# A change to a kernel

A Trainium2 kernel in raw Bass. Each change is traced through the code before it is run; then its result is given, and at the end why.

## The inputs

From the reference program:

~~~python
D_MODEL = 1024
BATCH = 1
SEQ = 1024
DEPTH = 2
D_MIX = 2 * D_MODEL
N_GROUPS = 4
GROUP_W = D_MIX // N_GROUPS
HEAD_DIM = 64
N_HEADS = GROUP_W // HEAD_DIM
EPS = 1e-6
GLA_DK = HEAD_DIM // 2
GLA_DV = HEAD_DIM
GLA_RANK = 16
GLA_NORMALIZER = 16.0
GLA_CHUNK = 64
Q_BLOCK = 128
MLA_Q_RANK = D_MODEL // 4
MLA_KV_RANK = D_MODEL // 8
MLA_NOPE = HEAD_DIM
MLA_ROPE = HEAD_DIM // 2
MLA_V = HEAD_DIM
ROPE_THETA = 10000.0
LRU_BLOCKS = N_HEADS
LRU_BW = GROUP_W // LRU_BLOCKS
CONV_W = 4
LRU_C = 8.0
IN_SIZES = (
    D_MIX,
    N_HEADS * GLA_DK, N_HEADS * GLA_DK,
    N_HEADS * GLA_DV, GLA_RANK,
    GROUP_W, GROUP_W, GROUP_W, N_HEADS,
    MLA_Q_RANK, MLA_KV_RANK, MLA_ROPE,
    GROUP_W,
)
D_IN = sum(IN_SIZES)
kernel_name = "hymba_style_gla_fox_mla_rglru"
~~~

The reference program's inputs, by name, type and shape:

~~~text
x: float32 [1, 1024, 1024]
positions: int32 [1, 1024]
norm_g: float32 [2, 1024]
w_in: float32 [2, 1024, 5560]
w_out: float32 [2, 2048, 1024]
gla_w_up: float32 [2, 16, 256]
gla_b_up: float32 [2, 256]
gla_g_out: float32 [2, 64]
fox_b_f: float32 [2, 8]
fox_g_q: float32 [2, 64]
fox_g_k: float32 [2, 64]
mla_g_cq: float32 [2, 256]
mla_w_uq: float32 [2, 256, 768]
mla_g_ckv: float32 [2, 128]
mla_w_ukv: float32 [2, 128, 1024]
mla_g_q: float32 [2, 96]
mla_g_k: float32 [2, 96]
lru_conv_w: float32 [2, 4, 512]
lru_conv_b: float32 [2, 512]
lru_w_r: float32 [2, 8, 64, 64]
lru_b_r: float32 [2, 512]
lru_w_i: float32 [2, 8, 64, 64]
lru_b_i: float32 [2, 512]
lru_lam: float32 [2, 512]
~~~

## The kernel

This version passes the check below. Parts that the changes do not touch are left out, as marked.

~~~python
from contextlib import ExitStack
import numpy as np
import concourse.bass as bass
from concourse import mybir
ALU = mybir.AluOpType
ACT = mybir.ActivationFunctionType
F32 = mybir.dt.float32
F32R = mybir.dt.float32r
BF16 = mybir.dt.bfloat16
I32 = mybir.dt.int32
AX_X = mybir.AxisListType.X
P = 128
# ... lines 13 to 20 left out
HH = 4
# ... lines 22 to 26 left out
LEVELS = 7
Q_RANK, KV_RANK, ROPE = D_MODEL // 4, D_MODEL // 8, HEAD // 2
# ... lines 29 to 31 left out
NEG, KEEP = -1e30, 3e38
IN_SIZES = (D_MIX, 256, 256, 512, RANK, 512, 512, 512, HEADS, Q_RANK, KV_RANK, ROPE, GROUP_W)
COL = np.concatenate([[0], np.cumsum(IN_SIZES)]).tolist()
# ... lines 35 to 43 left out
A_QT, A_KT = 0, 8192
A_Y_HI0, A_SMALL, A_TOK = 75840, 85056, 90432
A_FV, A_FQ, A_FK = 49216, 73792, 82240
A_NORM = 73792
class Signal:
    def __init__(self, k, name, n):
        self.sem = k.sem(name)
        self.base = k.spent.get(name, 0)
        k.spent[name] = self.base + n
    def at(self, n):
        return self.base + n
class Chain:
    def __init__(self, eng, sem):
        self.eng, self.sem, self.n = eng, sem, 0
    def __call__(self, ins):
        self.n += 1
        ins.then_inc(self.sem, 1)
        self.eng.wait_ge(self.sem, self.n)
        return ins
class Trunk:
    def __init__(self, nc, dram, out, ctx):
        self.nc, self.dram, self.out, self.ctx = nc, dram, out, ctx
        self.sems, self.spent, self.named = {}, {}, {}
        self.h_hi = self.at("h_hi", H_HI, [P, KT, SEQ], F32R)
        self.h_lo = self.at("h_lo", H_LO, [P, KT, SEQ], F32R)
        c = CONST
# ... lines 70 to 76 stand in the diff
        self.cum = self.at("fox_cum", c + 3072, [P, TT, HEADS])
        self.f_tok = self.at("fox_f", c + 3328, [P, TT, HEADS])
        self.rope_gain = self.at("mla_rope_gain", c + 3584, [P, 2, ROPE])
        self.fox_gain = [self.at(f"fox_{x}_gain", c + 3840 + 32 * i, [FOX_D, 1]) for i, x in enumerate("qk")]
        self.mla_gain = [self.at(f"mla_{x}_gain", c + 3904 + 32 * i, [MLA_D, 1]) for i, x in enumerate("qk")]
        self.eps = self.at("eps", c + 3968, [P, 1])
        self.ss = self.at("norm_ss", c + 4000, [P, TT])
        self.rstd = self.at("norm_rstd", c + 4032, [P, TT])
        self.max_rows = self.at("max_rows", c + 4064, [P, HH])
        self.w_raw = [self.at(f"w_raw{i}", W_SET[i], [P, KT * CHUNK_MAX]) for i in range(2)]
        self.w_hi = [self.at(f"w_hi{i}", W_SET[i] + SET, [P, KT * CHUNK_MAX], F32R) for i in range(2)]
        self.w_lo = [self.at(f"w_lo{i}", W_SET[i] + 2 * SET, [P, KT * CHUNK_MAX], F32R) for i in range(2)]
        self.chunks, self.chunk_of, self.units, self.unit_of = [], {}, [], {}
        self.ring, self.turn, self.holder = (0, 1, 2, 3), 0, {}
        self.w_landed = [self.sem(f"w_landed{i}") for i in range(2)]
        self.w_rounded, self.w_split = self.sem("w_rounded"), self.sem("w_split")
        self.unit_done = self.sem("unit_done")
        self.evac_sem = {"act": self.sem("act_evac"), "dve": self.sem("dve_evac")}
        self.x_in = [self.sem(f"x_in{t}") for t in range(TT)]
        self.x_stored = [self.sem(f"x_stored{t}") for t in range(TT)]
        self.rows_read = 0
        self.psum = ctx.enter_context(nc.psum_tensor("psum", [P, 8, BANK], F32))
    def at(self, name, offset, shape, dt=F32):
        self.named[name] = self.named.get(name, 0) + 1
        name += f"_{self.named[name]}" if self.named[name] > 1 else ""
        return self.nc.alloc_sbuf_tensor_at(name, shape, dt, offset=BASE + offset)
# ... lines 103 to 109 left out
        before = [j for j, c in enumerate(self.chunks) if c["set"] == which]
# ... lines 111 to 113 left out
    def add_unit(self, layer, name, part, by):
# ... lines 115 to 117 left out
        nth = 1 + sum(1 for unit in self.units if unit[2] == by)
# ... lines 119 to 161 left out
    def split_done(self, eng, layer, name):
        eng.wait_ge(self.w_split, self.chunk_of[layer, name] + 1)
# ... lines 164 to 166 left out
        before = self.units[u][5]
# ... lines 168 to 195 left out
    def wait_unit(self, eng, layer, name, *part):
        eng.wait_ge(self.unit_done, self.u(layer, name, *part) + 1)
# ... lines 198 to 201 left out
    def evacuated(self, eng, layer, name, *part):
        by, nth = self.units[self.u(layer, name, *part)][2:4]
        eng.wait_ge(self.evac_sem[by], nth)
C_PARTS = [(m, n) for m in range(2) for n in range(2)]
OUT_GROUPS = [(h, n) for h in range(2) for n in range(2)]
def plan_norm_units(k, layer):
    k.add_chunk(layer, "v1", "T", C_AV, CHUNK, 0)
    k.add_chunk(layer, "v2", "T", C_AV + CHUNK, CHUNK_MAX, 1)
# ... lines 210 to 215 left out
def plan_layer(k, layer):
# ... lines 217 to 247 left out
    chunk("fq1", "T", C_BQ + HALF_W, HALF_W, 0)
    chunk("fk1", "T", C_BK + HALF_W, HALF_W, 1)
    chunk("fv1", "T", C_BV + HALF_W, HALF_W + HEADS, 0)
# ... lines 251 to 255 left out
    chunk("fq0", "T", C_BQ, HALF_W, 0)
    chunk("fk0", "T", C_BK, HALF_W, 1)
    k.add_chunk(layer, "fv0", "T", C_BV, HALF_W, 0)
# ... lines 259 to 263 left out
    chunk("lat1", "T", C_CQ, Q_RANK, 0)
    chunk("lat2", "T", C_CKV, KV_RANK + ROPE, 1)
# ... lines 266 to 271 left out
class Norm:
    BANKS = (4, 6)
    def __init__(self, k, layer, rows):
# ... lines 275 to 278 left out
        self.loaded = Signal(k, "gain_loaded", 16)
        self.rstd_ready, self.normed = Signal(k, "norm_rstd", TT), Signal(k, "normed", TT)
        self.turned, self.hi_done, self.lo_done = (Signal(k, n, 2 * TT) for n in ("norm_turned", "h_hi_done", "h_lo_done"))
    def load(self, sp):
        sp.dma_start(self.gain[:, :], bcast_rows(self.k.dram["norm_g"][self.layer], P)).then_inc(self.loaded.sem, 16)
    def wait_row(self, eng, t):
        k = self.k
        if self.layer == 0:
            eng.wait_ge(k.x_in[t], 16)
        else:
            k.evacuated(eng, self.layer - 1, "outC1", t)
# ... lines 290 to 295 left out
    def scale(self, dve, t):
        k = self.k
        if t == 0:
            dve.wait_ge(self.loaded.sem, self.loaded.at(16))
# ... lines 300 to 316 left out
    def at(self, t, j):
        return slice(None), slice(4 * j, 4 * j + 4), slice(t * P, (t + 1) * P)
# ... lines 319 to 338 left out
class Out:
    def __init__(self, k, layer, name, y, hi, rows):
        self.k, self.layer, self.name, self.hi, self.rows = k, layer, name, hi, rows
        self.y = [(tile, k.area(f"{name}_y_lo{i}", a, [P, n, SEQ], F32R), n) for i, (tile, a, n) in enumerate(y)]
        self.lo_of = [(lo, c) for _, lo, n in self.y for c in range(n)]
        self.nth = k.rows_read
        k.rows_read += 1
        self.y_hi, self.y_lo = Signal(k, "y_hi", 2), Signal(k, "y_lo", 2)
# ... lines 347 to 352 left out
    def row_stored(self, eng, t):
        eng.wait_ge(self.k.x_stored[t], 16 * (self.nth + 1))
# ... lines 355 to 358 left out
    def round(self, act, h):
        at = slice(h * BANK, (h + 1) * BANK)
        c = 0
        for y, _, n in self.y:
# ... lines 363 to 365 left out
    def rest(self, eng, h):
        at = slice(h * BANK, (h + 1) * BANK)
        eng.wait_ge(self.y_hi.sem, self.y_hi.at(h + 1))
        c = 0
        for y, lo, n in self.y:
            last = eng.tensor_tensor(lo[:, :, at], y[:, :, at], self.hi[h][:, c:c + n, :].bitcast(F32),
# ... lines 372 to 383 left out
    def part(self, pe, i, h, n, x):
# ... lines 385 to 390 left out
        for c in range(CT):
            if i == 1:
                lo, at = self.lo_of[c]
                y = lo[:, at, (4 * h + x) * P:(4 * h + x + 1) * P]
# ... lines 395 to 422 left out
        at = self.rows[t][:, n * BANK:(n + 1) * BANK]
        dve.tensor_tensor(at, at, ps, ALU.add).then_inc(k.evac_sem["dve"], 1)
class Gla:
# ... lines 426 to 433 left out
    def __init__(self, k, layer):
# ... lines 435 to 458 left out
        self.masks = k.area("gla_masks", s + 3872, [P, LEVELS, HALF], I32)
# ... lines 460 to 466 left out
        (self.loaded, self.masks_loaded, self.a_turned, self.a_copied, self.z_done, self.z_biased, self.logs, self.exponents,
         self.decays, self.products, self.scored, self.masked, self.chunk_ends, self.k_end_turned, self.k_end_copied,
         self.out_done, self.state_product, self.state_new, self.squares, self.mean, self.rstd_ready, self.normed,
         self.y_turned, self.y_ready, self.end_decays) = (Signal(k, name, count) for name, count in n.items())
    def load(self, sp):
        k, d = self.k, self.k.dram
        sp.dma_start(self.w_up[:, :], d["gla_w_up"][self.layer]).then_inc(self.loaded.sem, 16)
        sp.dma_start(self.head_mask[:, :], d["c_head_mask"]).then_inc(self.loaded.sem, 16)
        with k.nc.allow_non_contiguous_dma(reason="256 biases, 64 gains"):
            sp.dma_start(self.b_up[:, :], d["gla_b_up"][self.layer].rearrange("(g p) -> p g", p=P))\
              .then_inc(self.loaded.sem, 16)
            for i in range(P // HEAD):
                sp.dma_start(self.g_out[i * HEAD:(i + 1) * HEAD, :],
                             d["gla_g_out"][self.layer].rearrange("(p a) -> p a", a=1)).then_inc(self.loaded.sem, 16)
    def load_masks(self, sp):
        sp.wait_ge(self.a_turned.sem, self.a_turned.at(self.N16))
        sp.dma_start(self.masks[:, :, :], self.k.dram["c_masks"]).then_inc(self.masks_loaded.sem, 16)
# ... lines 484 to 508 left out
    def z(self, pe):
        pe.wait_ge(self.loaded.sem, self.loaded.at(80))
# ... lines 511 to 517 left out
    def bias_z(self, dve):
        dve.wait_ge(self.loaded.sem, self.loaded.at(80))
# ... lines 520 to 543 left out
    def level_products(self, eng, c, level):
        e = self.halves(self.E[:, c % 2, level - 1, :, :], level)
        q, kk = (self.halves(x[:, :, self.tok(c)], level) for x in (self.qT, self.kT))
        eng.tensor_tensor(e[:, :, :, 0, :], kk[:, :, :, 0, :], e[:, :, :, 0, :], ALU.mult)
        ql = self.ql[:, level - 1, :, :].rearrange("p g (n b) -> p g n b", b=self.HALF >> (level - 1))
        return eng.tensor_tensor(ql, q[:, :, :, 1, :], e[:, :, :, 1, :], ALU.mult)
# ... lines 550 to 575 left out
        at = (P if b == 0 else 0) + self.HALF * x
# ... lines 577 to 601 left out
    def mask_batch(self, dve, c, b):
# ... lines 603 to 612 left out
        for x, level in enumerate(self.BATCHES[b]):
# ... lines 614 to 616 left out
            m = self.masks[:, level - 1, :].rearrange("p (n b) -> p n b", b=B).unsqueeze(1)\
# ... lines 618 to 660 left out
        at = self.E[:, c % 2, :LEVELS, :, :]
        act.activation(at, at, ACT.Exp, scale=1.0 / 16.0)
# ... lines 663 to 752 left out
        at = self.sg[:, ct, n * BANK:(n + 1) * BANK]
        dve.scalar_tensor_tensor(out=at, in0=self.k.psum[:, self.B_Y + u % 4, :], scalar=self.g_out[:, 0:1], in1=at,
                                 op0=ALU.mult, op1=ALU.mult).then_inc(self.y_ready.sem, 1)
class Lru:
# ... lines 757 to 759 left out
    def __init__(self, k, layer):
# ... lines 761 to 774 left out
        (self.loaded, self.zeroed, self.blocks, self.conv_done, self.r_product, self.i_product, self.r_ready, self.i_ready,
         self.handover, self.gx_done, self.tau_ready, self.square, self.u_ready, self.root,
         self.done) = (Signal(k, name, count) for name, count in n.items())
    def load(self, sp):
        d = self.k.dram
        with self.k.nc.allow_non_contiguous_dma(reason="per-channel vectors"):
            for j in range(CONV_W):
                sp.dma_start(self.conv_w[:, j, :], d["lru_conv_w"][self.layer, j, :].rearrange("(m p) -> p m", p=P))\
                  .then_inc(self.loaded.sem, 16)
            for j, name in enumerate(("lru_conv_b", "lru_b_r", "lru_b_i", "lru_lam")):
                sp.dma_start(self.vec[:, j, :], d[name][self.layer].rearrange("(m p) -> p m", p=P))\
                  .then_inc(self.loaded.sem, 16)
# ... lines 787 to 812 left out
    def prepare_dve(self, dve, link):
        link(dve.memset(self.dx[:, :, :self.PAD], 0.0))
        dve.wait_ge(self.loaded.sem, self.loaded.at(128))
# ... lines 816 to 885 left out
class Fox:
    def __init__(self, k, layer):
# ... lines 888 to 890 left out
        self.z, self.az, self.ls, self.before = small
        self.bias = k.area("fox_b", t + 1024, [P, HEADS])
        n = {"fox_loaded": 48, "fox_handover": 2, "fox_logs": 1, "cum_product": 1, "cum_done": 1}
        self.loaded, self.handover, self.logs, self.product, self.cum_done = (Signal(k, a, b) for a, b in n.items())
    def load(self, sp):
        d = self.k.dram
        sp.dma_start(self.bias[:, :], bcast_rows(d["fox_b_f"][self.layer], P)).then_inc(self.loaded.sem, 16)
        with self.k.nc.allow_non_contiguous_dma(reason="64 gains"):
            for g, name in zip(self.k.fox_gain, ("fox_g_q", "fox_g_k")):
                sp.dma_start(g[:HEAD, :], d[name][self.layer].rearrange("(p a) -> p a", a=1)).then_inc(self.loaded.sem, 16)
    def logs_dve(self, dve, link):
        k = self.k
        q_gain, k_gain = k.fox_gain
        dve.wait_ge(self.loaded.sem, self.loaded.at(48))
# ... lines 905 to 938 left out
class FoxHalf:
    def __init__(self, k, layer, half):
# ... lines 941 to 946 left out
        self.squares, self.mean, self.rstd_ready, self.ready = (
            Signal(k, n, c) for n, c in (("fox_squares", 2), ("fox_mean", 2), ("fox_rstd", 2), ("fox_ready", 2)))
# ... lines 949 to 985 left out
class Attention:
    PR, QS, KS = 6, 3, 3
    def __init__(self, k, name, pairs, width, gains, k_slots, acc, r0, first, opening, small=None, keys_of=None):
        self.k, self.pairs, self.width, self.gains, self.keys_of, self.first = k, pairs, width, gains, keys_of, first
        self.opening = opening
        self.NP = len(pairs)
        self.items = [(p, c) for p in range(self.NP) for c in range(2)]
        self.NI = len(self.items)
        shape = [P, 2, 2, BANK]
        w = W_SET[1]
        self.q_both = [k.at(f"{name}_q{i}", w + 8192 * i, shape, F32R) for i in range(self.QS)]
        self.q_hi, self.q_lo = ([q[:, x, :, :] for q in self.q_both] for x in range(2))
        if keys_of is not None:
            self.k_hi, self.k_lo = keys_of.k_hi, keys_of.k_lo
        else:
            self.k_both = [k.area(f"{name}_k{i}", a, shape, F32R) for i, a in enumerate(k_slots)]
            self.k_hi, self.k_lo = ([kk[:, x, :, :] for kk in self.k_both] for x in range(2))
        small = w + 3 * 8192 if small is None else AREA + small
        self.M = width // 32 * 32
        self.R = width + HH
        self.nm = k.at(f"{name}_nm", small, [P, 2, 2, HH, 3])
        self.nmax = k.at(f"{name}_nmax", small + 192, [P, self.NI, 2, self.R - self.M])
        self.p = k.area(f"{name}_p", A_XT, [P, self.PR, BANK])
        self.r0 = k.area(f"{name}_r0", r0, [P, BANK])
        self.t = k.area(f"{name}_t", r0 + 2048, [P, BANK])
        self.acc = k.area(f"{name}_acc", acc, [P, 2, 2, BANK])
        self.t_base = [sum(8 * (c + 1) for _, c in self.items[:i]) for i in range(self.NI + 1)]
        self.s_base = self.t_base
# ... lines 1014 to 1023 stand in the diff
            kind, a, b = use
            self.misc_end.append({"pre": (self.lo_done, 8 * a + b + 1), "m": (self.m_done, 2 * a + b + 1),
                                  "rs": (self.t_done, a + 1)}[kind])
    def misc_uses(self):
        yield from (("m", 0, g) if what == "m" else ("pre", 0, g) for what, g in self.opening)
        for i in range(self.NI):
            for j in range(self.n_units(i)):
                if self.pre_at(i, j) is not None:
                    yield ("pre", *self.pre_at(i, j))
                if self.m_at(i, j) is not None:
                    yield ("m", i + 1, self.m_at(i, j))
                if i and j == 3:
                    yield ("rs", i - 1, 0)
        yield ("rs", self.NI - 1, 0)
    def misc_bank(self, *use):
# ... lines 1039 to 1044 stand in the diff
    def pre_at(self, i, j):
        p, c = self.items[i]
        if c == 0 or p + 1 == self.NP:
            return None
        return {0: (p + 1, 0), 1: (p + 1, 1), 2: (p + 1, 2), 3: (p + 1, 3), 8: (p + 1, 4), 9: (p + 1, 5), 10: (p + 1, 6),
                11: (p + 1, 7)}.get(j)
    def scores_at(self, i, j):
        if i + 1 == self.NI:
            return range(0)
        if self.items[i][1] == 0:
            return range(3 * j, min(3 * j + 3, 16)) if j < 6 else range(0)
        return range(j - 5, j - 4) if 5 <= j < 13 else range(0)
    def m_at(self, i, j):
        if i + 1 == self.NI:
            return None
        return {5: 0, 7: 1}.get(j) if self.items[i][1] == 0 else {12: 0, 14: 1}.get(j)
    def score(self, i, n):
        c = self.items[i][1]
        a, rest = divmod(n, 4 * (c + 1))
        qt, part = 4 * c + rest // (c + 1), rest % (c + 1)
        return a, qt, part, part * BANK, min((part + 1) * BANK, (qt + 1) * P)
    def group(self, p, g):
        c, a, what = g // 4, g // 2 % 2, g % 2
        s = 2 * p + c
        if what == 0:
            return self.pairs[p]["q"], self.q_hi[s % self.QS], self.q_lo[s % self.QS], self.gains[0], a, c
        return self.pairs[p]["k"], self.k_hi[s % self.KS], self.k_lo[s % self.KS], self.gains[1], a, c
    def k_slot(self, p, half):
        return (2 * p + half) % self.KS
# ... lines 1074 to 1078 left out
    def turn(self, pe, p, g):
        k, D = self.k, self.width
        src, _, _, _, a, c = self.group(p, g)
# ... lines 1082 to 1088 left out
    def score_pe(self, pe, i, n):
        k = self.k
        p, c = self.items[i]
        a, qt, part, lo, hi = self.score(i, n)
        u = self.s_base[i] + n
        if n == 0:
            pe.wait_ge(self.hi_done.sem, self.hi_done.at(8 * p + 4 * (c + 1)))
        if u >= 2:
            pe.wait_ge(self.max_done.sem, self.max_done.at(u - 1))
        q, kk = self.q_hi[(2 * p + c) % self.QS], self.k_hi[self.k_slot(p, part)]
        out, x = k.psum[:, 2 + u % 2, :hi - lo], qt - 4 * c
        pe.matmul(out, q[:, a, x * P:(x + 1) * P], kk[:, a, :hi - lo], start=True, stop=True).then_inc(self.scores.sem, 1)
    def turn_max(self, pe, i, a):
        k = self.k
        self.misc_wait(pe, "m", i, a)
        pe.wait_ge(self.max_joined.sem, self.max_joined.at(2 * i + a + 1))
        pe.matmul(k.psum[self.M:self.R, self.misc_bank("m", i, a), :P], self.nmax[:, i, a, :], k.ident[:, :], start=True,
                  stop=True).then_inc(self.m_turned.sem, 1)
    def scores_turned(self, pe, i, j):
        k = self.k
        p, c = self.items[i]
        kb, a, lo = self.unit(i, j)
        u = self.t_base[i] + j
        if j == 0:
            pe.wait_ge(self.lo_done.sem, self.lo_done.at(8 * p + 4 * (c + 1)))
        if u >= 2:
            pe.wait_ge(self.exp_done.sem, self.exp_done.at(u - 1))
        out = k.psum[:, u % 2, lo:]
        qs, ks = (2 * p + c) % self.QS, self.k_slot(p, kb // 4)
        keys = slice(kb % 4 * P, (kb % 4 + 1) * P)
        pe.matmul(out, self.k_hi[ks][:, a, keys], self.q_lo[qs][:, a, lo:], start=True, stop=False)
# ... lines 1120 to 1135 stand in the diff
                  self.p[:, u % self.PR, lo:], start=(kb == 0), stop=(kb == 4 * c + 3)).then_inc(self.pv_done.sem, 1)
    def row_sums(self, pe, i):
        self.misc_wait(pe, "rs", i, 0)
        pe.wait_ge(self.acc_done.sem, self.acc_done.at(self.t_base[i + 1]))
        for a in range(2):
            last = pe.matmul(self.k.psum[a * HEAD:(a + 1) * HEAD, self.misc_bank("rs", i, 0), :], self.k.ones[:, :HEAD],
                             self.acc[:, i % 2, a, :], start=True, stop=True)
        last.then_inc(self.rs_done.sem, 1)
    def tensor(self, pe):
        late = []
        for i in range(self.NI):
            for j in range(self.n_units(i)):
                self.scores_turned(pe, i, j)
                late.append((i, j))
                if j % 2 and len(late) > 2:
                    self.pv(pe, *late.pop(0))
                    self.pv(pe, *late.pop(0))
                if self.pre_at(i, j) is not None:
                    self.turn(pe, *self.pre_at(i, j))
                for n in self.scores_at(i, j):
                    self.score_pe(pe, i + 1, n)
                if self.m_at(i, j) is not None:
                    self.turn_max(pe, i + 1, self.m_at(i, j))
                if i and j == 3:
                    self.row_sums(pe, i - 1)
        self.pv(pe, *late[0])
        self.pv(pe, *late[1])
    def end_pe(self, pe):
        self.row_sums(pe, self.NI - 1)
    def round_group(self, act, p, g):
        D = self.width
        _, hi, _, gain, a, c = self.group(p, g)
        if (p, g) in ((0, 0), (0, 4), (1, 0)):
            ready = self.blank if self.keys_of is None else self.zeroed
            act.wait_ge(ready.sem, ready.at(1 + 2 * p + g // 4))
        act.wait_ge(self.turned.sem, self.turned.at(8 * p + g + 1))
        act.activation(hi[:D, a, :], self.k.psum[:D, self.misc_bank("pre", p, g), :], ACT.Copy, scale=gain[:D, 0:1])\
           .then_inc(self.hi_done.sem, 1)
    def exponent(self, act, i, j):
        _, _, lo = self.unit(i, j)
        u = self.t_base[i] + j
        act.wait_ge(self.st_done.sem, self.st_done.at(u + 1))
        if u >= self.PR:
            act.wait_ge(self.pv_done.sem, self.pv_done.at(u - self.PR + 1))
            act.wait_ge(self.acc_done.sem, self.acc_done.at(u - self.PR + 1))
        act.activation(self.p[:, u % self.PR, lo:], self.k.psum[:, u % 2, lo:], ACT.Exp).then_inc(self.exp_done.sem, 1)
    def invert(self, act, i):
        act.wait_ge(self.rs_done.sem, self.rs_done.at(i + 1))
        if i >= 1:
            act.wait_ge(self.u_done.sem, self.u_done.at(i))
        act.activation(self.r0[:, :], self.k.psum[:, self.misc_bank("rs", i, 0), :], ACT.Ln).then_inc(self.ln_done.sem, 1)
        act.wait_ge(self.ln_done.sem, self.ln_done.at(i + 1))
        act.activation(self.r0[:, :], self.r0[:, :], ACT.Exp, scale=-1.0).then_inc(self.r0_done.sem, 1)
    def scalar(self, act, hook=None):
        for i in range(self.NI):
            for j in range(self.n_units(i)):
                self.exponent(act, i, j)
                if self.pre_at(i, j) is not None:
                    self.round_group(act, *self.pre_at(i, j))
                if i and j == 4:
                    self.invert(act, i - 1)
                if hook is not None:
                    hook(act, i, j)
    def end_act(self, act):
        self.invert(act, self.NI - 1)
    def blank_rows(self, pool, i):
        if i:
            before = self.blank if self.keys_of is None else self.zeroed
            pool.wait_ge(before.sem, before.at(i))
        pool.memset(self.q_both[i][self.M:, :, :, :].bitcast(F32), 0.0).then_inc(self.zeroed.sem, 1)
        if self.keys_of is None:
# ... lines 1207 to 1209 left out
            pool.memset(self.k_lo[i][self.M:self.R, :, :].bitcast(F32), 1.0).then_inc(self.blank.sem, 1)
    def blank_maxima(self, dve):
        last = dve.memset(self.nm[:, :, :, :, :], KEEP)
# ... lines 1213 to 1215 left out
    def rest_of_group(self, dve, p, g):
        D = self.width
        _, hi, lo, gain, a, c = self.group(p, g)
        dve.wait_ge(self.hi_done.sem, self.hi_done.at(8 * p + g + 1))
        dve.scalar_tensor_tensor(out=lo[:D, a, :], in0=self.k.psum[:D, self.misc_bank("pre", p, g), :],
                                 scalar=gain[:D, 0:1], in1=hi[:D, a, :].bitcast(F32), op0=ALU.mult,
                                 op1=ALU.subtract).then_inc(self.lo_done.sem, 1)
    def maximum(self, dve, i, n):
        k, c = self.k, self.items[i][1]
        a, qt, part, lo, hi = self.score(i, n)
        u = self.s_base[i] + n
        dve.wait_ge(self.scores.sem, self.scores.at(u + 1))
        x, w = qt - 4 * c, hi - lo
        ps = k.psum[:, 2 + u % 2, :]
        if n % (4 * (c + 1)) == 0:
            if i >= 2:
                dve.wait_ge(self.max_joined.sem, self.max_joined.at(2 * (i - 2) + a + 1))
            if a == 0 and i < 2:
                dve.wait_ge(self.started.sem, self.started.at(1))
        nm = self.nm[:, c, a, x, :]
        if part < c:
            dve.tensor_reduce(nm[:, 0:1], ps, AX_X, ALU.max, negate=True).then_inc(self.max_done.sem, 1)
            return
        if w > P:
            dve.tensor_reduce(nm[:, 1:2], ps[:, :w - P], AX_X, ALU.max, negate=True)
        dve.tensor_tensor_reduce(ps[:, w - P:w], ps[:, w - P:w], k.mask_bf[:, :], -1.0, KEEP, ALU.add, ALU.min,
                                 nm[:, 2:3]).then_inc(self.max_done.sem, 1)
        if x == 3:
            dve.wait_ge(self.max_done.sem, self.max_done.at(u + 1))
            dve.tensor_reduce(self.nmax[:, i, a, self.width - self.M:], self.nm[:, c, a, :, :], AX_X, ALU.min)\
               .then_inc(self.max_joined.sem, 1)
    def place_max(self, dve, i, a):
        p, c = self.items[i]
        r, n = slice(self.M, self.R), self.R - self.M
        dve.wait_ge(self.m_turned.sem, self.m_turned.at(2 * i + a + 1))
        dve.tensor_tensor(self.q_hi[(2 * p + c) % self.QS][r, a, :].rearrange("r (x q) -> r x q", x=HH),
                          self.k.psum[r, self.misc_bank("m", i, a), :P].unsqueeze(1).to_broadcast([n, HH, P]),
                          self.k.max_rows[r, :].unsqueeze(2).to_broadcast([n, HH, P]), ALU.mult)\
           .then_inc(self.m_done.sem, 1)
    def refine(self, dve, i):
        dve.wait_ge(self.r0_done.sem, self.r0_done.at(i + 1))
        if i >= 1:
            dve.wait_ge(self.scaled.sem, self.scaled.at(i))
        dve.scalar_tensor_tensor(out=self.t[:, :], in0=self.k.psum[:, self.misc_bank("rs", i, 0), :], scalar=-1.0,
                                 in1=self.r0[:, :], op0=ALU.mult, op1=ALU.mult).then_inc(self.t_done.sem, 1)
        dve.wait_ge(self.t_done.sem, self.t_done.at(i + 1))
        dve.scalar_tensor_tensor(out=self.t[:, :], in0=self.t[:, :], scalar=2.0, in1=self.r0[:, :],
                                 op0=ALU.add, op1=ALU.mult).then_inc(self.u_done.sem, 1)
    def gate_at(self, i):
        p, c = self.items[i]
        return self.pairs[p]["gate"][:, c * BANK:(c + 1) * BANK]
    def out(self, dve, i):
        at = self.gate_at(i)
        dve.wait_ge(self.pv_done.sem, self.pv_done.at(self.t_base[i + 1]))
        dve.wait_ge(self.scaled.sem, self.scaled.at(i + 1))
        dve.tensor_tensor(at, self.k.psum[:, 4 + i % 2, :], at, ALU.mult).then_inc(self.y_done.sem, 1)
    def vector(self, dve, hook=None):
        for i in range(self.NI):
            for j in range(self.n_units(i)):
                if self.pre_at(i, j) is not None:
                    self.rest_of_group(dve, *self.pre_at(i, j))
                for n in self.scores_at(i, j):
                    self.maximum(dve, i + 1, n)
                if self.m_at(i, j) is not None:
                    self.place_max(dve, i + 1, self.m_at(i, j))
                if i and j == 4:
                    self.refine(dve, i - 1)
                if i and j == 6:
                    self.out(dve, i - 1)
                if hook is not None:
                    hook(dve, i, j)
    def end_dve(self, dve):
        self.refine(dve, self.NI - 1)
        self.out(dve, self.NI - 1)
    def add(self, pool, i, j):
        kb, a, lo = self.unit(i, j)
# ... lines 1292 to 1297 stand in the diff
            pool.tensor_copy(acc, p).then_inc(self.acc_done.sem, 1)
        else:
            pool.wait_ge(self.acc_done.sem, self.acc_done.at(u - 1))
            pool.tensor_tensor(acc, acc, p, ALU.add).then_inc(self.acc_done.sem, 1)
    def scale_gate(self, pool, i):
        at = self.gate_at(i)
# ... lines 1304 to 1309 stand in the diff
            for j in range(self.n_units(i)):
                self.add(pool, i, j)
                if i and j == 5:
                    self.scale_gate(pool, i - 1)
                if hook is not None:
                    hook(pool, i, j)
    def end_pool(self, pool):
        self.scale_gate(pool, self.NI - 1)
    def wait_y(self, eng):
        eng.wait_ge(self.y_done.sem, self.y_done.at(self.NI))
    def wait_scores(self, eng):
        eng.wait_ge(self.exp_done.sem, self.exp_done.at(self.t_base[-1]))
        eng.wait_ge(self.max_done.sem, self.max_done.at(self.s_base[-1]))
    def wait_operands(self, eng):
        eng.wait_ge(self.st_done.sem, self.st_done.at(self.t_base[-1]))
def rope(dve, link, cos, sin, src, dst, tmp):
    HR = ROPE // 2
    lead = (slice(None),) * (len(src.shape) - 1)
    z1, z2 = src[lead + (slice(0, HR),)], src[lead + (slice(HR, ROPE),)]
    o1, o2 = dst[lead + (slice(0, HR),)], dst[lead + (slice(HR, ROPE),)]
    a, b, c = tmp
    dve.tensor_tensor(a, z1, cos, ALU.mult)
    dve.tensor_tensor(b, z2, sin, ALU.mult)
    link(dve.tensor_tensor(c, z1, sin, ALU.mult))
    link(dve.tensor_tensor(z2, z2, cos, ALU.mult))
    dve.tensor_tensor(o1, a, b, ALU.subtract)
    return dve.tensor_tensor(o2, c, z2, ALU.add)
class Latent:
# ... lines 1338 to 1340 left out
    def __init__(self, k, layer):
# ... lines 1342 to 1354 left out
        (self.loaded, self.squares, self.mean, self.rstd_ready, self.normed, self.turned, self.evacd,
         self.kr_done) = (Signal(k, a, b) for a, b in n.items())
    def load(self, sp):
        k, d = self.k, self.k.dram
        sp.dma_start(self.gain[:, :Q_RANK], bcast_rows(d["mla_g_cq"][self.layer], P)).then_inc(self.loaded.sem, 16)
        sp.dma_start(self.gain[:, Q_RANK:], bcast_rows(d["mla_g_ckv"][self.layer], P)).then_inc(self.loaded.sem, 16)
        for i, (g, name) in enumerate(zip(k.mla_gain, ("mla_g_q", "mla_g_k"))):
            with k.nc.allow_non_contiguous_dma(reason="64 gains"):
                sp.dma_start(g[:HEAD, :], d[name][self.layer, 0:HEAD].rearrange("(p a) -> p a", a=1))\
                  .then_inc(self.loaded.sem, 16)
            sp.dma_start(k.rope_gain[:, i, :], bcast_rows(d[name][self.layer, HEAD:MLA_D], P)).then_inc(self.loaded.sem, 16)
# ... lines 1366 to 1386 left out
    def scale_dve(self, dve):
        dve.wait_ge(self.loaded.sem, self.loaded.at(96))
# ... lines 1389 to 1420 left out
class MlaHalf:
# ... lines 1422 to 1424 left out
    def __init__(self, k, layer, half, lat, v):
# ... lines 1426 to 1428 left out
        at = self.W_AT[half]
# ... lines 1430 to 1435 left out
        (self.loaded, self.squares, self.mean, self.rstd_ready, self.q_ready,
         self.k_ready) = (Signal(k, a, b) for a, b in n.items())
        N, HR = TT * HH, ROPE // 2
        self.sq_v = self.sq[:, :N // 2 * MLA_D].rearrange("p (n e) -> p n e", e=MLA_D)
# ... lines 1440 to 1442 left out
        self.parts = [x[:, i * N // 2:(i + 1) * N // 2, :] for x in (self.q_all, self.k_all) for i in range(2)]
    def load(self, sp):
        d, half = self.k.dram, self.half
        sp.dma_start(self.w_uq[:, :, :], d["mla_w_uq"][self.layer].rearrange("(c p) n -> p c n", p=P)
                     [:, :, half * self.QW:(half + 1) * self.QW]).then_inc(self.loaded.sem, 16)
        sp.dma_start(self.w_ukv[:, :], d["mla_w_ukv"][self.layer][:, half * self.KVW:(half + 1) * self.KVW])\
          .then_inc(self.loaded.sem, 16)
    def expand(self, pe, t):
        k, tok = self.k, slice(t * P, (t + 1) * P)
        if t == 0:
            pe.wait_ge(self.loaded.sem, self.loaded.at(32))
# ... lines 1454 to 1494 left out
        k_ms = self.ms[:, 2:4, :].rearrange("p a n -> p (a n)")
        dve.tensor_tensor(self.k_all[:, :, :HEAD], self.k_all[:, :, :HEAD], head_bcast(k_ms, HEAD), ALU.mult)
        dve.tensor_tensor(self.kk[:, :, :, HEAD:], self.lat.kr_rot[:, :, :].unsqueeze(1).to_broadcast([P, HH, TT, ROPE]),
                          k_ms.rearrange("p (h t) -> p h t", h=HH).unsqueeze(3).to_broadcast([P, HH, TT, ROPE]), ALU.mult)\
           .then_inc(self.k_ready.sem, 1)
    def scale_queries(self, dve, link):
        q_ms = self.ms[:, 0:2, :].rearrange("p a n -> p (a n)")
        link(dve.tensor_tensor(self.q_all, self.q_all, head_bcast(q_ms, MLA_D), ALU.mult))
    def gain_queries(self, dve, link):
        link(dve.tensor_tensor(self.q_all[:, :, HEAD:], self.q_all[:, :, HEAD:],
                               self.k.rope_gain[:, 0, :].unsqueeze(1).to_broadcast([P, TT * HH, ROPE]), ALU.mult))
    def rotate_queries(self, dve, link):
        k = self.k
        def over_heads(x):
            return x[:, :, :].unsqueeze(1).to_broadcast([P, HH, TT, ROPE // 2])
        rope(dve, link, over_heads(k.cos), over_heads(k.sin), self.q[:, :, :, HEAD:], self.q[:, :, :, HEAD:], self.tmp)\
            .then_inc(self.q_ready.sem, 1)
class Setup:
    HR = ROPE // 2
    def __init__(self, k):
        self.k = k
        HR = self.HR
        self.pos_i = k.area("pos_i", A_V, [P, TT], I32)
        self.pos_f = k.area("pos_f", A_V + 32, [P, TT])
        self.freq = k.area("freq", A_V + 64, [P, HR])
# ... lines 1520 to 1530 stand in the diff
        sp.dma_start(self.freq[:, :], d["c_freq"]).then_inc(self.loaded.sem, 16)
# ... lines 1532 to 1538 stand in the diff
        C1 = float(np.float32(6.28125))
        C2 = 8116.0 / 2 ** 22
        C3 = float(np.float32(TWO_PI - C1 - C2))
        MAGIC = float(1.5 * 2 ** 23)
        ang, turns, comp, low = (x[:, :, :] for x in (self.ang, self.turns, self.comp, self.low))
        self.wait_consts(dve)
        link(dve.tensor_copy(self.pos_f[:, :], self.pos_i[:, :]))
        link(dve.tensor_tensor(ang, head_bcast(self.pos_f[:, :], HR),
                               self.freq[:, :].unsqueeze(1).to_broadcast([P, TT, HR]), ALU.mult))
        link(dve.tensor_scalar(turns, ang, 1.0 / TWO_PI, MAGIC, ALU.mult, ALU.add))
        link(dve.tensor_scalar(turns, turns, -MAGIC, None, ALU.add))
        for c in (C1, C2, C3):
            link(dve.scalar_tensor_tensor(out=ang, in0=turns, scalar=-c, in1=ang, op0=ALU.mult, op1=ALU.add))
        link(dve.tensor_scalar(turns, ang, -1.0, None, ALU.mult))
        link(dve.tensor_tensor(comp, turns, ang, ALU.max))
        dve.tensor_scalar(turns, ang, -1.0, float(np.pi), ALU.mult, ALU.add)
        link(dve.tensor_scalar(low, ang, -1.0, -float(np.pi), ALU.mult, ALU.add))
        link(dve.tensor_tensor(ang, ang, turns, ALU.min))
        link(dve.tensor_tensor(ang, ang, low, ALU.max))
        dve.tensor_scalar(comp, comp, -1.0, float(np.pi / 2), ALU.mult, ALU.add).then_inc(self.angles.sem, 1)
    def sine_act(self, act):
        k = self.k
        act.wait_ge(self.angles.sem, self.angles.at(1))
        act.activation(k.sin[:, :, :], self.ang[:, :, :], ACT.Sin)
        act.activation(k.cos[:, :, :], self.comp[:, :, :], ACT.Sin).then_inc(self.done.sem, 1)
class Layer:
# ... lines 1565 to 1596 left out
    def fox_pairs(self, f):
        def pair(p):
            return {"q": lambda a, t: f.q[:, 2 * p + a, t, :], "k": lambda a, t: f.kk[:, 2 * p + a, t, :],
                    "v": lambda a, kb: f.v[:, kb, (2 * p + a) * HEAD:(2 * p + a + 1) * HEAD],
# ... lines 1601 to 1603 left out
    def mla_pair(self, p):
# ... lines 1605 to 1609 left out
        return {"q": lambda a, t: m.q[:, h + a, t, :], "k": lambda a, t: m.kk[:, h + a, t, :],
                "v": lambda a, kb: self.v_all[:, kb, (2 * p + a) * HEAD:(2 * p + a + 1) * HEAD],
# ... lines 1612 to 1617 left out
    def rows_stored(self, eng, out):
        for t in range(TT):
            out.row_stored(eng, t)
# ... lines 1621 to 1624 left out
        before = layers[L - 1] if L else None
# ... lines 1626 to 1721 left out
def open_fox(pe, att, unit, product, banks_free):
    unit(pe, 0)
    att.turn(pe, 0, 0)
    att.turn(pe, 0, 1)
    unit(pe, 1)
# ... lines 1727 to 1801 left out
def scalar_program(act, k, setup, layers):
    link = Chain(act, k.sem("act_chain"))
    act.preload_act_table_set("natural_log_exp_and_others")
    act.wait_ge(setup.ones_set.sem, setup.ones_set.at(1))
# ... lines 1806 to 2013 left out
def scalar_mla(act, k, link, a):
# ... lines 2015 to 2058 left out
    def split_first(act, i, j):
        if (i, j) == (1, 8):
            k.round_chunk(act, L, "outC0")
        if (i, j) == (7, 9):
            act.wait_ge(a.attC.y_done.sem, a.attC.y_done.at(7))
            a.outC.round(act, 0)
    a.attC.scalar(act, split_first)
def vector_program(dve, k, setup, layers):
    link = Chain(dve, k.sem("dve_chain"))
    dve.memset(k.eps[:, :], EPS)
    dve.memset(k.ones[:, :], 1.0).then_inc(setup.ones_set.sem, 1)
# ... lines 2070 to 2378 left out
def trunk_kernel(nc, dram, out):
    with ExitStack() as ctx:
# ... lines 2381 to 2390 left out
        with nc.Block() as block:
            @block.tensor
            def _(pe):
                tensor_program(pe, k, setup, layers)
            @block.scalar
            def _(act):
                scalar_program(act, k, setup, layers)
            @block.vector
            def _(dve):
                vector_program(dve, k, setup, layers)
            @block.gpsimd
            def _(pool):
                gpsimd_program(pool, k, layers)
            @block.sync
            def _(sp):
                sync_program(sp, k, setup, layers)
def constants():
    i = np.arange(P)
    masks = np.zeros((P, LEVELS, P // 2), np.int32)
    t = np.arange(P // 2)
    for j in range(LEVELS):
        B = 64 >> j
        masks[:, j, :] = (i[:, None] // (2 * B) == t[None, :] // B) & ((i[:, None] // B) % 2 == 0)
    bf16 = mybir.dt.np(BF16)
    max_rows = np.zeros((P, HH), np.float32)
    max_rows[HEAD] = 1.0
    for first in (FOX_D, MLA_D):
        max_rows[first:first + HH] = np.eye(HH)
    freq = (10000.0 ** (-np.arange(ROPE // 2, dtype=np.float32) / np.float32(ROPE // 2))).astype(np.float32)
# ... lines 2420 to 2426 stand in the diff
        "c_head_mask": (i[:, None] // DK == np.arange(HH)[None, :]).astype(np.float32),
        "c_freq": np.tile(freq[None, :], (P, 1)),
    }
_INS = ["x", "positions", "norm_g", "w_in", "w_out", "gla_w_up", "gla_b_up", "gla_g_out", "fox_b_f", "fox_g_q",
        "fox_g_k", "mla_g_cq", "mla_w_uq", "mla_g_ckv", "mla_w_ukv", "mla_g_q", "mla_g_k", "lru_conv_w",
        "lru_conv_b", "lru_w_r", "lru_b_r", "lru_w_i", "lru_b_i", "lru_lam"]
def kernel(**inputs):
    import concourse.bacc as bacc
    from concourse.bass_utils import run_bass_kernel_spmd
    nc = bacc.Bacc("TRN2", target_bir_lowering=False, num_devices=1)
    arrays, dram = {}, {}
    for name, a in list((n, inputs[n]) for n in _INS) + list(constants().items()):
        a = np.ascontiguousarray(a)
        arrays[f"in_{name}_dram"] = a
        dram[name] = nc.dram_tensor(f"in_{name}_dram", a.shape, mybir.dt.from_np(a.dtype), kind="ExternalInput").ap()
    out = nc.dram_tensor("out_0_dram", (1, SEQ, D_MODEL), F32, kind="ExternalOutput").ap()
    trunk_kernel(nc, dram, out)
    r = run_bass_kernel_spmd(nc, [arrays], core_ids=[0])
    return r.results[0]["out_0_dram"]
~~~

## The check

Each version is built for the chip and then run in the instruction-level simulator with its race detector on. The run must end, and the outputs must be finite and agree with the reference within bounds. A version can fail by a data race, a semaphore race, a deadlock, NaN or inf, wrong values, a read of memory that it has not written, or a refusal by the build. The simulator fills memory that was never written with NaN and refuses most reads of bytes that still belong to an earlier tile. The race detector takes semaphore waits and drains, with what follows from them, as order. Queue order serves between TensorE's matmuls and transposes, except in the row-tile case below; on another engine it does not order a compute instruction's write after an earlier compute instruction's read, whatever the distance. It also counts as data races, when nothing orders them, two engines on one PSUM bank and 32-partition quadrant, reads included; two matmuls from different row tiles of one tiling mode into one bank and quadrant; and two Pool instructions in which different Q7 cores both read or both write the same 16 partitions, the cores being counted from each operand's start partition. A wait on an engine's compute instruction covers its earlier compute instructions. Most reads of SBUF or PSUM bytes last written under another tensor's name are refused, padding included.

## Change 1, to the kernel above

~~~diff
--- before.py
+++ after.py
@@ -70,7 +70,6 @@
         self.ident = self.at("ident", c, [P, P])
         self.ones = self.at("ones", c + 512, [P, P])
         self.upper = self.at("upper", c + 1024, [P, P])
-        self.ident_bf = self.at("ident_bf", c + 1536, [P, P], BF16)
         self.mask_bf = self.at("mask_bf", c + 1792, [P, P], BF16)
         self.cos = self.at("cos", c + 2048, [P, TT, ROPE // 2])
         self.sin = self.at("sin", c + 2560, [P, TT, ROPE // 2])
@@ -1014,10 +1013,10 @@
         T, G, N = self.t_base[-1], 8 * self.NP, self.NI
         n = {"zeroed": 6 if keys_of is None else 3, "blank": 3 if keys_of is None else 0, "started": 1, "turned": G, "hi_done": G, "lo_done": G, "scores": T, "max_done": T, "max_joined": 2 * N,
              "m_turned": 2 * N, "m_done": 2 * N, "st_done": T, "exp_done": T, "pv_done": T, "acc_done": T, "rs_done": N,
-             "ln_done": N, "r0_done": N, "t_done": N, "u_done": N, "scaled": N, "y_done": N}
+             "ln_done": N, "r0_done": N, "t_done": N, "u_done": N, "scaled": N, "y_done": N, "cut": 8 * N}
         (self.zeroed, self.blank, self.started, self.turned, self.hi_done, self.lo_done, self.scores, self.max_done, self.max_joined, self.m_turned,
          self.m_done, self.st_done, self.exp_done, self.pv_done, self.acc_done, self.rs_done, self.ln_done, self.r0_done,
-         self.t_done, self.u_done, self.scaled, self.y_done) = (Signal(k, "att_" + a, b) for a, b in n.items())
+         self.t_done, self.u_done, self.scaled, self.y_done, self.cut) = (Signal(k, "att_" + a, b) for a, b in n.items())
         self.misc, self.misc_end = {}, []
         for use in self.misc_uses():
             self.misc[use] = len(self.misc_end)
@@ -1039,6 +1038,8 @@
         return 6 + self.misc[use] % 2
     def n_units(self, i):
         return 8 * (self.items[i][1] + 1)
+    def cuts(self, i, j):
+        return 8 * i + j - 8 * self.items[i][1] + 1
     def unit(self, i, j):
         kb = j // 2
         return kb, j % 2, max(0, kb * P - self.items[i][1] * BANK)
@@ -1120,16 +1121,16 @@
         if j < 2:
             pe.wait_ge(self.m_done.sem, self.m_done.at(2 * i + a + 1))
         pe.matmul(out, self.k_hi[ks][:, a, keys], self.q_hi[qs][:, a, lo:], start=False, stop=False)
-        diagonal = kb >= 4 * c
-        last = pe.matmul(out, self.k_lo[ks][:, a, keys], self.q_hi[qs][:, a, lo:], start=False, stop=not diagonal)
-        if diagonal:
-            last = pe.matmul(k.psum[:, u % 2, lo:lo + P], k.mask_bf[:, :], k.ident_bf[:, :], start=False, stop=True)
-        last.then_inc(self.st_done.sem, 1)
+        pe.matmul(out, self.k_lo[ks][:, a, keys], self.q_hi[qs][:, a, lo:], start=False, stop=True)\
+          .then_inc(self.st_done.sem, 1)
     def pv(self, pe, i, j):
         p, c = self.items[i]
         kb, a, lo = self.unit(i, j)
         u = self.t_base[i] + j
-        pe.wait_ge(self.exp_done.sem, self.exp_done.at(u + 1))
+        if kb >= 4 * c:
+            pe.wait_ge(self.cut.sem, self.cut.at(self.cuts(i, j)))
+        else:
+            pe.wait_ge(self.exp_done.sem, self.exp_done.at(u + 1))
         if j == 0 and i >= 2:
             pe.wait_ge(self.y_done.sem, self.y_done.at(i - 1))
         pe.matmul(self.k.psum[a * HEAD:(a + 1) * HEAD, 4 + i % 2, lo:], self.pairs[p]["v"](a, kb),
@@ -1292,6 +1293,11 @@
         u = self.t_base[i] + j
         pool.wait_ge(self.exp_done.sem, self.exp_done.at(u + 1))
         acc, p = self.acc[:, i % 2, a, lo:], self.p[:, u % self.PR, lo:]
+        if kb >= 4 * self.items[i][1]:
+            own = p[:, :P]
+            pool.affine_select(own, own, [[1, P]], ALU.is_ge, self.zero, base=0, channel_multiplier=-1)\
+                .then_inc(self.cut.sem, 1)
+            pool.wait_ge(self.cut.sem, self.cut.at(self.cuts(i, j)))
         if kb == 0:
             if i >= 2:
                 pool.wait_ge(self.rs_done.sem, self.rs_done.at(i - 1))
@@ -1304,6 +1310,7 @@
         pool.wait_ge(self.u_done.sem, self.u_done.at(i + 1))
         pool.tensor_tensor(at, at, self.t[:, :], ALU.mult).then_inc(self.scaled.sem, 1)
     def gpsimd(self, pool, hook=None):
+        self.zero = pool.to_reg(0.0)
         ready = self.blank if self.keys_of is None else self.zeroed
         pool.wait_ge(ready.sem, ready.at(3))
         for i in range(self.NI):
@@ -1520,11 +1527,10 @@
         self.ang, self.turns, self.comp, self.low = (k.area(f"rope_{n}", A_V + 128 + 512 * i, [P, TT, HR])
                                                      for i, n in enumerate(("ang", "turns", "comp", "low")))
         self.loaded, self.angles, self.done, self.ones_set = (
-            Signal(k, n, c) for n, c in (("consts", 112), ("angles", 1), ("cos_done", 1), ("ones_set", 1)))
+            Signal(k, n, c) for n, c in (("consts", 96), ("angles", 1), ("cos_done", 1), ("ones_set", 1)))
     def load(self, sp):
         k, d = self.k, self.k.dram
         sp.dma_start(k.ident[:, :], d["c_ident"]).then_inc(self.loaded.sem, 16)
-        sp.dma_start(k.ident_bf[:, :], d["c_ident_bf"]).then_inc(self.loaded.sem, 16)
         sp.dma_start(k.max_rows[:, :], d["c_max_rows"]).then_inc(self.loaded.sem, 16)
         sp.dma_start(k.mask_bf[:, :], d["c_mask_bf"]).then_inc(self.loaded.sem, 16)
         sp.dma_start(k.upper[:, :], d["c_upper"]).then_inc(self.loaded.sem, 16)
@@ -1532,7 +1538,7 @@
         with k.nc.allow_non_contiguous_dma(reason="4 KB of positions"):
             sp.dma_start(self.pos_i[:, :], d["positions"][0].rearrange("(t p) -> p t", p=P)).then_inc(self.loaded.sem, 16)
     def wait_consts(self, eng):
-        eng.wait_ge(self.loaded.sem, self.loaded.at(112))
+        eng.wait_ge(self.loaded.sem, self.loaded.at(96))
     def angles_dve(self, dve, link):
         HR = self.HR
         TWO_PI = 2.0 * np.pi
@@ -2420,7 +2426,6 @@
     return {
         "c_ident": np.eye(P, dtype=np.float32),
         "c_max_rows": max_rows,
-        "c_ident_bf": np.eye(P, dtype=np.float32).astype(bf16),
         "c_mask_bf": np.where(i[:, None] >= i[None, :], 0.0, NEG).astype(np.float32).astype(bf16),
         "c_upper": (i[:, None] <= i[None, :]).astype(np.float32),
         "c_masks": masks,
~~~

### Trace

1. Hunks in order.
 - `ident_bf` tile goes; its bytes at `c + 1536` fall idle.
 - `n` gains `"cut": 8 * N`, and the unpacking tuple gains `self.cut` last.
 - New `cuts(i, j)`, an index into that signal.
 - `scores_turned` loses the diagonal mask matmul; the `k_lo` x `q_hi` matmul now stops the group and carries `st_done`.
 - `pv` waits on `cut` instead of `exp_done` when `kb >= 4 * c`.
 - `add` gains a Pool `affine_select` on `self.p`, an increment of `cut` and a wait on it.
 - `gpsimd` creates `self.zero`.
 - `Setup` drops one load; "consts" and `wait_consts` go from 112 to 96.
 - `constants()` drops `c_ident_bf`.

2. Constants. Do 96 increments match the loads? The remaining loads are ident, max_rows, mask_bf, upper, freq and pos_i: 6 x 16 = 96. Before, 7 x 16 = 112. `mask_bf` is still loaded and still read in `maximum`. `kernel` iterates `constants().items()`, so the missing array needs no other edit. Every printed use of `ident_bf` is removed; the left-out lines are not visible.

3. Signal order. The dict ends `"y_done": N, "cut": 8 * N` and the tuple ends `self.y_done, self.cut`. The order agrees, and the name becomes `att_cut`, with `base` accumulated by `Signal` across instances. One more semaphore is taken; the total cannot be formed from the printed lines.

4. Count of cuts. Units of item i run `j` from 0 to 8(c+1)-1, with kb = j//2. The condition kb >= 4c gives j >= 8c, hence eight units per item.
 - Item 0 (c=0): j=0 gives 1, j=7 gives 8.
 - Item 1 (c=1): j=8 gives 8+8-8+1 = 9, j=15 gives 16.
 - Item 2 (c=0): j=0 gives 17.
 - Last item N-1 (c=1), j=15: 8(N-1)+8 = 8N, the signal's size.

 Pool issues them in exactly this order, and only Pool increments, so each value names one select.

5. Mask geometry. Does the select keep the same triangle? The old product gave out[m, n] = mask_bf[n, m], which is 0 where n >= m; partition m is the key and column n the query. The select's index is 0 + j - partition, kept where >= 0, so query >= key. The block is `p[:, :P]` of a view that starts at `lo`. For c=1, kb=4, lo = 512-512 = 0; for kb=7, lo = 384 and the block is 384..511. For c=0, kb=3, lo = 384. Each is the block the old matmul addressed as `lo:lo + P`. Columns to the right are later queries, which keep every key. The triangle agrees.

6. PSUM group. Without the mask matmul the third matmul has `stop=True`, on `out` over `lo:`. The Trainium skill says the last-matmul flag has no observable effect on hardware. `st_done` rides on the last writing matmul, so ACT still reads after all three.

7. Order around slot `u % 6`. Exp(u) writes it; Pool waits `exp_done(u+1)` before the select; the wait on `cut` then precedes the add's read. PE's `pv` on a diagonal unit waits the same `cut` value, which itself follows exp(u). Reuse: exp(u+6) waits `pv_done` and `acc_done` for u, and the add follows the cut. Neither a write after read nor a read after write is loose. Is the `[P, 128]` select a core clash on Pool? Both operands and the following add start at partition 0, and the wait separates them. `p` lies in SBUF, legal for Pool, and the exp wrote all of `lo:` under that name.

8. Cycle check: PE now waits for Pool. In item i, PE at j=3 issues `pv(i,0)` and `pv(i,1)`, needing Pool's `add(i,0)` and `add(i,1)`; then `row_sums(i-1)`. Pool's blocking step is `scale_gate(i-1)`, after `add(i,5)`. That needs `u_done` from `refine` at DVE (i,4), which needs `invert` at ACT (i,4), which needs row sums from PE (i,3). Before that, PE needs cuts up to (i,1) only; Pool gives these before its gate. `add(i,0)` with i >= 2 waits `rs_done(i-1)`, from row_sums(i-2), issued in item i-1 at j=3. PE at (i,7) of a c=0 item needs cuts (i,4), (i,5), both inside adds that precede the gate. Units 6 and 7 of a c=0 item are taken at (i+1,1), after the gate has been released. ACT at exp(i,6) needs `pv(i,0)`, issued at PE (i,3). The tail pairs `late[0]`, `late[1]` need cuts 8N-1 and 8N, from Pool's last adds. No cycle in the printed programs. Pool's hooks are left out, so their waits cannot be checked against the shorter lag.

9. Values. The running maximum still uses `mask_bf`, so it covers allowed keys only, and exp now meets future keys with no -1e30. Can the result exceed fp32? For normalised queries and keys the excess is limited by the gains. For the forget-gated attention the future side adds minus the sum of log f over up to 127 tokens; about 0.69 per token would reach roughly 88, the edge of fp32 exp. The draw of the bias is not printed. An inf would sit only in the strictly masked half of the diagonal block, and the select replaces rather than multiplies, so 0 lands there before `pv` and `add` read it. Infinities, if any, do not propagate. Sums over `acc` then count the same entries as before, since exp of -1e30 was 0.

10. Builder side. `self.zero` is assigned at the head of `gpsimd`, before any `add`. The fill is passed as a register; no printed line contradicts that form, and the Trainium skill does not say.

11. Weighing. The riskiest new access is the in-place Pool write of `p` between exp and PE's read; `pe.wait_ge(self.cut.sem, self.cut.at(self.cuts(i, j)))` closes it, and `acc_done` closes the slot's reuse. What remains open is an intermediate inf in the gated attention and the unseen hooks. A pass is forecast.

Verdict before the run: it passes the check (chance of passing: 77 in 100).

### Result

The version produced NaN or inf.

~~~text
NonfiniteError: dt.float32@psum_set:[[4096, 128], [1, 512]]_acted has 135 nonfinite elements, 0.20599365234375%
~~~

## Trying a fix

Step 9 names the likely fault: unmasked future scores overflow `exponent`'s `ACT.Exp`. The 128 partitions by 512 PSUM columns fit a diagonal unit with `lo` 0; 135 nonfinite elements are 0.206% of 65536. The select comes too late, so the argument must be capped on ACT before Exp.

~~~diff
--- before.py
+++ after.py
@@ -71,4 +71,5 @@
         self.ones = self.at("ones", c + 512, [P, P])
         self.upper = self.at("upper", c + 1024, [P, P])
+        self.exp_cap = self.at("exp_cap", c + 1536, [P, 1])
         self.mask_bf = self.at("mask_bf", c + 1792, [P, P], BF16)
         self.cos = self.at("cos", c + 2048, [P, TT, ROPE // 2])
@@ -1014,8 +1015,9 @@
         n = {"zeroed": 6 if keys_of is None else 3, "blank": 3 if keys_of is None else 0, "started": 1, "turned": G, "hi_done": G, "lo_done": G, "scores": T, "max_done": T, "max_joined": 2 * N,
              "m_turned": 2 * N, "m_done": 2 * N, "st_done": T, "exp_done": T, "pv_done": T, "acc_done": T, "rs_done": N,
-             "ln_done": N, "r0_done": N, "t_done": N, "u_done": N, "scaled": N, "y_done": N, "cut": 8 * N}
+             "ln_done": N, "r0_done": N, "t_done": N, "u_done": N, "scaled": N, "y_done": N, "cut": 8 * N, "capped": 8 * N}
         (self.zeroed, self.blank, self.started, self.turned, self.hi_done, self.lo_done, self.scores, self.max_done, self.max_joined, self.m_turned,
          self.m_done, self.st_done, self.exp_done, self.pv_done, self.acc_done, self.rs_done, self.ln_done, self.r0_done,
-         self.t_done, self.u_done, self.scaled, self.y_done, self.cut) = (Signal(k, "att_" + a, b) for a, b in n.items())
+         self.t_done, self.u_done, self.scaled, self.y_done, self.cut,
+         self.capped) = (Signal(k, "att_" + a, b) for a, b in n.items())
         self.misc, self.misc_end = {}, []
         for use in self.misc_uses():
@@ -1180,5 +1182,12 @@
             act.wait_ge(self.pv_done.sem, self.pv_done.at(u - self.PR + 1))
             act.wait_ge(self.acc_done.sem, self.acc_done.at(u - self.PR + 1))
-        act.activation(self.p[:, u % self.PR, lo:], self.k.psum[:, u % 2, lo:], ACT.Exp).then_inc(self.exp_done.sem, 1)
+        p, scores = self.p[:, u % self.PR, lo:], self.k.psum[:, u % 2, lo:]
+        if j >= 8 * self.items[i][1]:
+            cap = self.k.exp_cap[:, 0:1]
+            act.activation(p, scores, ACT.Relu, bias=cap, scale=-1.0).then_inc(self.capped.sem, 1)
+            act.wait_ge(self.capped.sem, self.capped.at(self.cuts(i, j)))
+            act.activation(p, p, ACT.Exp, bias=cap, scale=-1.0).then_inc(self.exp_done.sem, 1)
+        else:
+            act.activation(p, scores, ACT.Exp).then_inc(self.exp_done.sem, 1)
     def invert(self, act, i):
         act.wait_ge(self.rs_done.sem, self.rs_done.at(i + 1))
@@ -2073,4 +2082,5 @@
     link = Chain(dve, k.sem("dve_chain"))
     dve.memset(k.eps[:, :], EPS)
+    dve.memset(k.exp_cap[:, :], 8.0)
     dve.memset(k.ones[:, :], 1.0).then_inc(setup.ones_set.sem, 1)
     for a in layers:
~~~

Relu(8 - s), then Exp(8 - y), gives exp(min(s, 8)): no overflow, and allowed scores stay below the cap unless the rounded maximum errs by over 8. The `capped` wait orders the in-place read, and `ones_set` covers the memset. Eight capped units per item match `8 * N`. The risks are one more semaphore, the extra rounding, and Pool faults that the infinity hid, such as a left-out hook's waits. A pass is more likely. Chance of passing: 77 in 100.

The patched version passed the check.

The pass confirms that capping the argument before Exp clears the message; the patched version was not run on a chip. The patch cures the overflow and keeps the Pool select. It gives up one Exp per diagonal unit for a Relu, a wait and an Exp, and would clip an allowed score above 8. "must be capped on ACT" is too strong: VectorE may also write fp32 PSUM before Exp.

## Why change 1 failed

The deciding rule is the check's: an activation's output must be finite, whatever overwrites it later. Before change 1 the matmul of `k.mask_bf` with `k.ident_bf` added `NEG` to the future keys in PSUM, so their exp was 0.

On a chip, probably only the checker objects: the adder waits for `cut` and so does the diagonal `pv`, so both read after the select. That the select discards inf is taken from its evident meaning; it was not run on a chip.

The trace in hindsight. Step 9 reached the place and closed it wrongly: it put the future side at the edge of fp32 exp and then wrote "Infinities, if any, do not propagate."

That assumed only the final outputs are judged. The check lists "NaN or inf" as a failure of its own, and the exponential writes `p` before any select can run. Two printed facts showed the risk: on the diagonal block `maximum` takes its minimum over the negated scores with `k.mask_bf` added before the negation, and after change 1 nothing adds -1e30 to the scores that `exponent` reads. The maximum therefore no longer bounds what exp sees. The patched version restores a bound with `exp_cap`.

Step 11 listed the intermediate inf as open and still forecast a pass.

The counts in steps 2 and 4 and the triangle in step 5 hold on a recount. Step 8 is loose in saying PE at j=3 needs Pool's cuts: for an item with c = 1 those early units are not diagonal and wait on `exp_done`.

To carry over. When a causal mask moves from before an exponential to after it, check that the subtracted maximum also covers the masked entries, or that something else bounds them. If nothing does, the exponential itself can write inf, which this check rejects even though a later select removes it.
